# Moving the second expert bias out of the per-block down projection into a final gates-times-bias product accumulated in PSUM with the scattered rows

A Trainium2 kernel in raw Bass, reviewed for correctness before it was run.

## The reference

~~~python
import math
import jax, jax.numpy as jnp
from jax import lax
import numpy as np
D_MODEL = 1024
BATCH = 1
SEQ = 512
DEPTH = 1
CHUNK = 64
N_META = 16
Q_BLOCK = 128
HEAD_DIM = 64
H_SB = 8
H_DIFF = 4
D_SB = H_SB * HEAD_DIM
D_DIFF = H_DIFF * 2 * HEAD_DIM
D_MIX = D_SB + D_DIFF
D_IN = 3 * D_SB + 3 * D_DIFF
N_BUCKETS = 32
MAX_DISTANCE = 128
N_EXPERTS = 32
TOP_K = 4
D_FF = D_MODEL
SWIGLU_ALPHA = 1.702
SWIGLU_LIMIT = 7.0
EXPERT_BLOCK = 128
NORM_EPS = 1e-6
SUBLN_EPS = 1e-5
NEG_BIG = -1e30
kernel_name = "hymba_stickbreak_diffattn_gptoss_moe"
def rmsnorm(x, g, eps=NORM_EPS):
    xf = x.astype(jnp.float32)
    y = xf * lax.rsqrt(jnp.mean(xf * xf, axis=-1, keepdims=True) + eps)
    return (y * g.astype(jnp.float32)).astype(x.dtype)
def chunk_id(pos):
    return jnp.where(pos < N_META, 0, 1 + (pos - N_META) // CHUNK)
def chunk_end(p):
    return N_META if p < N_META else N_META + CHUNK * (1 + (p - N_META) // CHUNK)
def t5_bucket(rel):
    half = N_BUCKETS // 2
    max_exact = half // 2
    ret = jnp.where(rel > 0, half, 0)
    n = jnp.abs(rel)
    nf = jnp.maximum(n, 1).astype(jnp.float32)
    large = max_exact + (jnp.log(nf / max_exact) / math.log(MAX_DISTANCE / max_exact)
                         * (half - max_exact)).astype(jnp.int32)
    large = jnp.minimum(large, half - 1)
    return ret + jnp.where(n < max_exact, n, large)
def stick_breaking_attention(q, k, v):
    Lp = q.shape[1]
    scale = HEAD_DIM ** -0.5
    outs = []
    for start in range(0, Lp, Q_BLOCK):
        stop = start + Q_BLOCK
        z = jnp.einsum('bqhd,bkhd->bhqk', q[:, start:stop], k[:, :stop]).astype(jnp.float32) * scale
        qpos = start + jnp.arange(Q_BLOCK)
        kpos = jnp.arange(stop)
        earlier = kpos[None, :] < qpos[:, None]
        log_stay = jnp.where(earlier, jax.nn.log_sigmoid(-z), 0.0)
        between = lax.cumsum(log_stay, axis=3, reverse=True) - log_stay
        w = jnp.where(earlier, jnp.exp(jax.nn.log_sigmoid(z) + between), 0.0)
        outs.append(jnp.einsum('bhqk,bkhd->bqhd', w.astype(v.dtype), v[:, :stop]))
    return jnp.concatenate(outs, axis=1)
def differential_attention(q, k, v, rel_bias, lam, subln_gain, lambda_init):
    B_, Lp = q.shape[0], q.shape[1]
    scale = HEAD_DIM ** -0.5
    outs = []
    for start in range(0, Lp, Q_BLOCK):
        stop = start + Q_BLOCK
        kend = min(Lp, chunk_end(stop - 1))
        z = jnp.einsum('bqhd,bkhd->bhqk', q[:, start:stop], k[:, :kend]).astype(jnp.float32) * scale
        z = z.reshape(B_, H_DIFF, 2, Q_BLOCK, kend)
        qpos = start + jnp.arange(Q_BLOCK)
        kpos = jnp.arange(kend)
        bias = jnp.transpose(rel_bias[t5_bucket(kpos[None, :] - qpos[:, None])], (2, 0, 1))
        visible = chunk_id(kpos)[None, :] <= chunk_id(qpos)[:, None]
        z = jnp.where(visible, z + bias.astype(jnp.float32)[None, :, None], NEG_BIG)
        p = jax.nn.softmax(z, axis=-1)
        a = p[:, :, 0] - lam * p[:, :, 1]
        outs.append(jnp.einsum('bhqk,bkhe->bqhe', a.astype(v.dtype), v[:, :kend]))
    o = jnp.concatenate(outs, axis=1)
    return rmsnorm(o, subln_gain, SUBLN_EPS) * (1.0 - lambda_init)
def clamped_swiglu(hu):
    gate, lin = hu[..., :D_FF], hu[..., D_FF:]
    gate = jnp.minimum(gate, SWIGLU_LIMIT)
    lin = jnp.clip(lin, -SWIGLU_LIMIT, SWIGLU_LIMIT)
    return gate * jax.nn.sigmoid(SWIGLU_ALPHA * gate) * (lin + 1.0)
def moe(h, w_router, b_router, w1, b1, w2, b2):
    D_ = h.shape[-1]
    xf = h.reshape(-1, D_)
    T = xf.shape[0]
    logits = (xf @ w_router).astype(jnp.float32) + b_router.astype(jnp.float32)
    top_val, top_idx = lax.top_k(logits, TOP_K)
    gates = jax.nn.softmax(top_val, axis=-1)
    A = T * TOP_K
    flat_e = top_idx.reshape(-1)
    flat_tok = jnp.repeat(jnp.arange(T, dtype=jnp.int32), TOP_K)
    flat_g = gates.reshape(-1)
    order = jnp.argsort(flat_e)
    se, stok, sg = flat_e[order], flat_tok[order], flat_g[order]
    counts = jnp.bincount(flat_e, length=N_EXPERTS)
    starts = jnp.cumsum(counts) - counts
    padded = (counts + EXPERT_BLOCK - 1) // EXPERT_BLOCK * EXPERT_BLOCK
    pad_end = jnp.cumsum(padded)
    pad_start = pad_end - padded
    pos = pad_start[se] + jnp.arange(A) - starts[se]
    n_blocks = -(-A // EXPERT_BLOCK) + N_EXPERTS
    buf_tok = jnp.zeros((n_blocks * EXPERT_BLOCK,), jnp.int32).at[pos].set(stok)
    buf_g = jnp.zeros((n_blocks * EXPERT_BLOCK,), jnp.float32).at[pos].set(sg)
    blk_e = jnp.minimum(jnp.searchsorted(pad_end, jnp.arange(n_blocks) * EXPERT_BLOCK, side='right'),
                        N_EXPERTS - 1)
    def expert_block(args):
        tok, e = args
        xb = xf[tok]
        act = clamped_swiglu(xb @ w1[e] + b1[e])
        return act @ w2[e] + b2[e]
    y = lax.map(expert_block, (buf_tok.reshape(n_blocks, EXPERT_BLOCK), blk_e))
    y = y.reshape(-1, D_).astype(jnp.float32) * buf_g[:, None]
    out = jax.ops.segment_sum(y, buf_tok, num_segments=T)
    return out.astype(h.dtype).reshape(h.shape)
def setup_inputs(seed: int = 0) -> dict:
    key = jax.random.key(seed)
    ks = jax.random.split(key, 20)
    f32 = jnp.float32
    nrm = lambda k, shape, s: jax.random.normal(k, shape, f32) * s
    return {
        "x": nrm(ks[0], (BATCH, SEQ, D_MODEL), 1.0),
        "meta_tokens": nrm(ks[1], (N_META, D_MODEL), 1.0),
        "rel_bias": nrm(ks[2], (N_BUCKETS, H_DIFF), 0.3),
        "attn_norm": 1.0 + nrm(ks[3], (DEPTH, D_MODEL), 0.02),
        "w_in": nrm(ks[4], (DEPTH, D_MODEL, D_IN), D_MODEL ** -0.5),
        "w_out": nrm(ks[5], (DEPTH, D_MIX, D_MODEL), D_MIX ** -0.5),
        "lambda_q1": nrm(ks[6], (DEPTH, HEAD_DIM), 0.1),
        "lambda_k1": nrm(ks[7], (DEPTH, HEAD_DIM), 0.1),
        "lambda_q2": nrm(ks[8], (DEPTH, HEAD_DIM), 0.1),
        "lambda_k2": nrm(ks[9], (DEPTH, HEAD_DIM), 0.1),
        "subln_gain": 1.0 + nrm(ks[10], (DEPTH, 2 * HEAD_DIM), 0.02),
        "ffn_norm": 1.0 + nrm(ks[11], (DEPTH, D_MODEL), 0.02),
        "w_router": nrm(ks[12], (DEPTH, D_MODEL, N_EXPERTS), D_MODEL ** -0.5),
        "b_router": nrm(ks[13], (DEPTH, N_EXPERTS), 0.01),
        "w1": nrm(ks[14], (DEPTH, N_EXPERTS, D_MODEL, 2 * D_FF), D_MODEL ** -0.5),
        "b1": nrm(ks[15], (DEPTH, N_EXPERTS, 2 * D_FF), 0.01),
        "w2": nrm(ks[16], (DEPTH, N_EXPERTS, D_FF, D_MODEL), D_FF ** -0.5),
        "b2": nrm(ks[17], (DEPTH, N_EXPERTS, D_MODEL), 0.01),
        "final_norm": 1.0 + nrm(ks[18], (D_MODEL,), 0.02),
    }
def reference(x, meta_tokens, rel_bias, attn_norm, w_in, w_out, lambda_q1, lambda_k1,
              lambda_q2, lambda_k2, subln_gain, ffn_norm, w_router, b_router, w1, b1, w2, b2,
              final_norm):
    B_, S_ = x.shape[0], x.shape[1]
    meta = jnp.broadcast_to(meta_tokens[None].astype(x.dtype), (B_, N_META, D_MODEL))
    h = jnp.concatenate([meta, x], axis=1)
    L = S_ + N_META
    Lp = -(-L // Q_BLOCK) * Q_BLOCK
    split_at = [int(c) for c in np.cumsum([D_SB, D_SB, D_SB, D_DIFF, D_DIFF])]
    for layer in range(DEPTH):
        lambda_init = 0.8 - 0.6 * math.exp(-0.3 * layer)
        n = rmsnorm(h, attn_norm[layer])
        proj = jnp.pad(n @ w_in[layer], ((0, 0), (0, Lp - L), (0, 0)))
        sb_q, sb_k, sb_v, df_q, df_k, df_v = jnp.split(proj, split_at, axis=-1)
        sb_shape = (B_, Lp, H_SB, HEAD_DIM)
        o_sb = stick_breaking_attention(sb_q.reshape(sb_shape), sb_k.reshape(sb_shape),
                                        sb_v.reshape(sb_shape))
        lam = (jnp.exp(jnp.sum(lambda_q1[layer].astype(jnp.float32) * lambda_k1[layer].astype(jnp.float32)))
               - jnp.exp(jnp.sum(lambda_q2[layer].astype(jnp.float32) * lambda_k2[layer].astype(jnp.float32)))
               + lambda_init)
        o_df = differential_attention(df_q.reshape(B_, Lp, 2 * H_DIFF, HEAD_DIM),
                                      df_k.reshape(B_, Lp, 2 * H_DIFF, HEAD_DIM),
                                      df_v.reshape(B_, Lp, H_DIFF, 2 * HEAD_DIM),
                                      rel_bias, lam, subln_gain[layer], lambda_init)
        mix = jnp.concatenate([o_sb.reshape(B_, Lp, D_SB), o_df.reshape(B_, Lp, D_DIFF)], axis=-1)[:, :L]
        h = h + mix @ w_out[layer]
        h = h + moe(rmsnorm(h, ffn_norm[layer]), w_router[layer], b_router[layer],
                    w1[layer], b1[layer], w2[layer], b2[layer])
    h = rmsnorm(h, final_norm)
    return h[:, N_META:]
_drawn_inputs = setup_inputs
def setup_inputs(seed=0):
    import zlib
    import numpy as np
    out = dict(_drawn_inputs(seed))
    spreads = {}
    factors = {'lambda_k2': 4.229, 'b1': 8.0, 'b2': 8.0, 'final_norm': 2.905}
    for name, (base, spread) in spreads.items():
        noise = np.random.default_rng([zlib.crc32(name.encode()), seed]).standard_normal(out[name].shape)
        drawn = base * np.exp(spread * noise) if base else spread * noise
        out[name] = __import__('jax').numpy.asarray(drawn.astype(out[name].dtype))
    for name, factor in factors.items():
        out[name] = (out[name] * factor).astype(out[name].dtype)
    return out
~~~

## The kernel before

This version passed the check below.

Parts that the change does not touch are left out, as marked.

~~~python
import numpy as np
import concourse.bass as bass
from concourse import mybir
from contextlib import ExitStack
F32 = mybir.dt.float32
BF16 = mybir.dt.bfloat16
I32 = mybir.dt.int32
U32 = mybir.dt.uint32
ACT = mybir.ActivationFunctionType
ALU = mybir.AluOpType
AX = mybir.AxisListType
P = 128
D = 1024
KT = D // P
T = 512
TT = T // P
META = 16
NKEY = META + T
HD = 64
HS, HF = 8, 4
NE, TOPK = 32, 4
SLOTS = 32
Q = P // SLOTS
QD = D // Q
THR = T // SLOTS
AHEAD = 64
MAXBLK = (T * TOPK + NE * (SLOTS - 1)) // SLOTS
NG = MAXBLK + 7
CH = 8192
WID = [META + P * (t + 1) for t in range(TT)]
ZW = sum(WID)
HALVES = ((3, 0), (2, 1))
HW = ZW // 2
ROUNDS = HS
REL0 = NKEY - 1
NREL = 656
NEG, FAR = -1e30, 3e38
LAMBDA_INIT = 0.2
HID_LIMIT, HID_ALPHA = 7.0, 1.702
STRIDE = 17
C_ID, C_SLOT, C_EXP, C_D, C_B, C_R, C_CM, C_CA = 0, 128, 160, 161, 162, 163, 164, 165
NCA = 166
T_IE, T_IG, T_THR = 0, 32, 32 + NG
T_PL = T_THR + THR
NCT = T_PL + NE
B_MASK, B_TRI, B_ONE, B_TOK = 0, 128, 256, 384
NCB = 384 + 12
# ... lines 48 to 92 left out
def build(nc, I, out):
    ctx = ExitStack()
    with ctx:
        def sb(name, shape, dt=F32):
            return ctx.enter_context(nc.sbuf_tensor("sb_" + name, shape, dt))
        def sem(name):
            return ctx.enter_context(nc.semaphore(name))
        btab = nc.dram_tensor("btab", [HF, P, NREL], F32, kind="Internal")
        xfd = nc.dram_tensor("xfd", [Q * T + P, QD], F32, kind="Internal").ap()
        acc = nc.dram_tensor("accd", [T + SLOTS, D], F32, kind="Internal").ap()
# ... lines 103 to 130 left out
        ssd, rinvd, nxd, nyd = (dif[:, ofs + i * HF * TT:ofs + (i + 1) * HF * TT] for i in range(4))
        ofs += 4 * HF * TT
        losc = dif[:, ofs:ofs + 2 * HF * META]
        ofs += 2 * HF * META
        assert ofs <= CH
        fgain = arena[:, 0:D]
        fh = arena[:, D:5 * D].rearrange("p (t d) -> p t d", t=TT)
        fsq = arena[:, 5 * D:9 * D].rearrange("p (t d) -> p t d", t=TT)
        fg = arena[:, 9 * D:13 * D].rearrange("p (t d) -> p t d", t=TT)
        wo = slot(2)
        o = 3 * CH
        qs = arena[:, o:o + 4 * T].rearrange("p (f q) -> p f q", f=4)
        o += 4 * T
        qd = arena[:, o:o + 4 * T].rearrange("p (f q) -> p f q", f=4)
        o += 4 * T
        zmask = [arena[:, o + i * ZW:o + (i + 1) * ZW] for i in range(2)]
        assert o + 2 * ZW <= 4 * CH
        res = arena[:, 4 * CH - TT * D:4 * CH].rearrange("p (t d) -> p t d", t=TT)
        o = 4 * CH
# ... lines 150 to 170 left out
        lg = left[:, 288:320]
        v8 = left[:, 320:328]
        i8f = left[:, 328:332]
        e4 = left[:, 332:336]
        oh = left[:, 336:464].rearrange("p (k e) -> p k e", k=TOPK)
        ohg = left[:, 464:592].rearrange("p (k e) -> p k e", k=TOPK)
        gd = left[:, 592:624]
        gr = left[:, 624:656]
        rt = left[:, 656:664]
        work = sb("work", [P, 5 * 512])
        def turned(o):
            return work[:, o:o + QD].rearrange("p (j n) -> p j n", j=2)
        def pairs(rows, j):
            return rows.rearrange("p (n j) -> p j n", j=2)[:, j, :]
        xg = [work[:, 0:QD], work[:, QD:2 * QD]]
        xT = turned(2 * QD)
        gat = [work[:, 3 * QD:4 * QD], work[:, 4 * QD:5 * QD]]
        actT = turned(5 * QD)
        yb = [work[b * SLOTS:(b + 1) * SLOTS, 6 * QD:10 * QD] for b in range(2)]
# ... lines 190 to 212 left out
        ee = hot[:, 14:15].bitcast(BF16)
        later, at = (hot[:, 16 + i * NE // 2:16 + (i + 1) * NE // 2].bitcast(BF16) for i in range(2))
        erep = hot[:, 64:64 + P // 2].bitcast(BF16)
        cin = hot[:, 64 + P // 2:64 + P // 2 + NG // 2].bitcast(BF16)
        keyd, onesf, junk = (hot[:, 192 + i * NE:192 + (i + 1) * NE] for i in range(3))
        assert o + 2 * NREL <= 5 * 512
        later1, strib, onesb = cb[:, B_MASK:B_MASK + P], cb[:, B_TRI:B_TRI + P], cb[:, B_ONE:B_ONE + P]
        ca = sb("ca", [P, NCA])
        ident = ca[:, C_ID:C_ID + P]
        ball = sb("ball", [P, 3 * D], BF16)
        g6 = sb("g6", [P, TT, NE, 6], BF16)
        osq = sb("osq", [P, P])[:, :]
        g6c = sb("g6c", [P, TT, 6], BF16)
        rk = sb("rk", [P, TT, NE])
        slots = sb("slots", [P, TT, P], BF16)
        selb = sb("selb", [P, 2, SLOTS], BF16)
        egf = sb("egf", [P, NG])
        b64 = sb("b64", [P, NG])
        gates = sb("gates", [P, NG])
# ... lines 232 to 245 left out
        PS = ctx.enter_context(nc.psum_tensor("PS", [P, 8, 512], F32))
        PF = PS[:, :, :].rearrange("p b n -> p (b n)")
# ... lines 248 to 271 left out
        xf_out = [sem(f"xf_out{t}") for t in range(TT)]
        h_out, xfT_done, xfT_ready = sem("h_out"), sem("xfT_done"), sem("xfT_ready")
        lg_done, e4_in, e4_ready, msk_ready = sem("lg_done"), sem("e4_in"), sem("e4_ready"), sem("msk_ready")
        rank_done, nb_ready, bs_done, cmp_ready = sem("rank_done"), sem("nb_ready"), sem("bs_done"), sem("cmp_ready")
        tab_done, tab_ready = sem("tab_done"), sem("tab_ready")
        code_ready, codes_done, place_ready, places_done = (sem("code_ready"), sem("codes_done"), sem("place_ready"),
                                                          sem("places_done"))
        gather_turn, scatter_turn, idx_kept = sem("gather_turn"), sem("scatter_turn"), sem("idx_kept")
        added = sem("added")
        w1_full = [[sem(f"w1_full{par}{c}") for c in range(4)] for par in range(2)]
        w2_full = [[sem(f"w2_full{par}{c}") for c in range(2)] for par in range(2)]
        slots_ready, list_done, list_step, list_ready = (sem("slots_ready"), sem("list_done"),
                                                         sem("list_step"), sem("list_ready"))
        xg_in = [sem("xg_in0"), sem("xg_in1")]
        xT_done, xT_ready, sel_ready = sem("xT_done"), sem("xT_ready"), sem("sel_ready")
        up_done, y_done = sem("up_done"), sem("y_done")
        w1_read, w2_read = sem("w1_read"), sem("w2_read")
        gat_ready, sig_ready, hid_step, act_ready = sem("gat_ready"), sem("sig_ready"), sem("hid_step"), sem("act_ready")
        actT_done, actT_ready, y_ready, y_out = sem("actT_done"), sem("actT_ready"), sem("y_ready"), sem("y_out")
# ... lines 291 to 295 left out
        EARLY = 8
# ... lines 297 to 300 left out
        PSTEPS = KT * (len(units) - EARLY)
# ... lines 302 to 307 left out
        FIRST_SCORES = 20
        FILL = 2
        MT = (1, 2, 3, 4)
# ... lines 311 to 318 left out
        def _(sp):
            sp.dma_start(mx, I["meta_tokens"]).then_inc(meta_in, 16)
            sp.dma_start(gain, I["attn_norm"].to_broadcast([P, D])).then_inc(gain_in, 16)
            for t in range(TT):
                sp.dma_start(h[:, t, :], I["x"][t * P:(t + 1) * P, :]).then_inc(x_in[t], 16)
            sp.dma_start(gcol, I["subln_gain"].rearrange("a p -> p a")).then_inc(lam_in, 16)
            for j, n in enumerate(("lambda_q1", "lambda_k1", "lambda_q2", "lambda_k2")):
# ... lines 326 to 343 left out
            for t in range(TT):
                sp.dma_start(res[:, t, :], I["x"][t * P:(t + 1) * P, :]).then_inc(x_in[t], 16)
            wo_load(1)
            sp.wait_ge(stick_ready, ROUNDS)
# ... lines 348 to 367 left out
            sp.dma_start(acc[T:T + SLOTS, :], res[0:SLOTS, 0, :]).then_inc(h_out, 16)
            sp.dma_start(xfd[Q * T:Q * T + P, :], stage[1][:, 0:QD]).then_inc(xf_out[TT - 1], 16)
            for c in range(2):
                sp.dma_start(w2d(0, c), w2v(0, c)).then_inc(w2_full[0][c], 16)
            sp.wait_ge(h_out, 16 * (TT + 1))
            for t in range(TT):
                sp.wait_ge(xf_out[t], 32 if t == TT - 1 else 16)
            sp.wait_ge(tab_ready, 1)
            sp.wait_ge(xg_in[0], 16)
            w1_load(1, 1)
            w1_load(1, 3)
            for c in range(2):
                sp.dma_start(w2d(1, c), w2v(1, c)).then_inc(w2_full[1][c], 16)
            with sp.Fori(1, NE // 2) as i:
                for par in range(2):
                    e = sp.value_load(order[0:1, bass.ds(2 * i + par, 1)], min_val=0, max_val=NE - 1)
                    last = sp.value_load(btabi[0:1, bass.ds(2 * i + (par - 2), 1)], min_val=1, max_val=MAXBLK)
                    for c in range(4):
                        sp.wait_ge(w1_read, 4 * last + c)
                        sp.dma_start(w1t(par)[:, 2 * c:2 * c + 2, :],
                                     I["w1"][bass.ds(e, 1), c * QD:(c + 1) * QD, :]
                                     .rearrange("e (p j) n -> p (e j) n", j=2)).then_inc(w1_full[par][c], 16)
                    for c in range(2):
                        sp.wait_ge(w2_read if c == 0 else y_done, last)
                        sp.dma_start(w2d(par, c),
                                     I["w2"][bass.ds(e, 1), 2 * c * QD:2 * (c + 1) * QD, :]
                                     .rearrange("e (c p j) n -> p (e c) j n", c=2, j=2)).then_inc(w2_full[par][c], 16)
            nb = sp.value_load(btabi[0:1, NE - 1:NE], min_val=1, max_val=MAXBLK)
            sp.wait_ge(up_done, nb)
            sp.dma_start(fgain, I["final_norm"].to_broadcast([P, D])).then_inc(acc_in, 16)
            sp.wait_ge(y_out, nb * 16)
            for t in range(TT):
                sp.dma_start(fh[:, t, :], acc[t * P:(t + 1) * P, :]).then_inc(x_in[t], 16)
            for t in range(TT):
                sp.wait_ge(fin_odd if t % 2 else fin_ready, t // 2 + 1)
                sp.dma_start(out[t * P:(t + 1) * P, :], fg[:, t, :]).then_inc(out_out, 16)
            sp.wait_ge(out_out, 16 * TT)
        @block.gpsimd
        def _(pool):
            step = Steps(pool, pool_step)
            pool.dma_start(cstage, I["cb"]).then_inc(cb_in, 16)
            zero = Steps(pool, zeros_ready)
            zero(nc.gpsimd.memset(arena[:, 3 * CH + 8 * T:3 * CH + 8 * T + 2 * ZW], 0.0))
            pool.wait_ge(consts_ready, 2)
            for half, tiles in enumerate(HALVES):
                for s in range(2):
                    for end in (WID[tiles[0]], HW):
                        zero(nc.gpsimd.tensor_copy(zmask[half][:, s * HW + end - P:s * HW + end], later1))
            step(nc.gpsimd.memset(ball[:, :], 0.0))
            low = ball[0:NE, :]
            for c in range(3):
                src = I["b1"][:, c * D:(c + 1) * D] if c < 2 else I["b2"]
                pool.dma_start(bchunk, src).then_inc(bch_in, 16)
                pool.wait_ge(bch_in, 16 * (c + 1))
                cols = slice(c * D, (c + 1) * D)
                step(nc.gpsimd.tensor_copy(low[:, cols], bchunk))
                step(nc.gpsimd.tensor_tensor(bchunk, bchunk, low[:, cols], ALU.subtract))
                step(nc.gpsimd.tensor_copy(mid, bchunk))
                step(nc.gpsimd.tensor_copy(ball[NE:2 * NE, cols], mid))
                step(nc.gpsimd.tensor_tensor(bchunk, bchunk, mid, ALU.subtract))
                step(nc.gpsimd.tensor_copy(ball[2 * NE:3 * NE, cols], bchunk))
            nc.gpsimd.memset(ones1, 1.0).then_inc(ball_ready, 1)
            pool.wait_ge(ball_ready, 1)
            pool.wait_ge(bias_in, 16)
            nc.gpsimd.memset(bias[0:HD, :, NKEY - HD:NKEY], -NEG).then_inc(masked, 1)
            pool.wait_ge(masked, 1)
            pool.wait_ge(proj_done, EARLY)
# ... lines 435 to 438 left out
            def gather(n, b):
                if not (isinstance(n, int) and n == 0):
                    pool.wait_ge(gather_turn, n)
                pool.wait_ge(list_ready, n + 1)
                nc.gpsimd.tensor_tensor(sm[:, 36:37], ones1, ones1, ALU.mult).then_inc(gather_turn, 1)
                pool.indirect_dma_start(out=xg[b], out_offset=None, in_=xfd, in_offset=bass.IndirectOffsetOnAxis(
                    ap=gidx[:, b:b + 1], axis=0)).then_inc(xg_in[b], 16)
            def scatter(n, b):
                pool.wait_ge(scatter_turn, n + 1)
                pool.wait_ge(y_ready, 5 * n + 5)
                nc.gpsimd.tensor_tensor(sm[:, 37:38], ones1, ones1, ALU.mult).then_inc(scatter_turn, 1)
                pool.indirect_dma_start(out=acc, out_offset=bass.IndirectOffsetOnAxis(
                    ap=sidc[0:SLOTS, b:b + 1], axis=0), in_=yb[b], in_offset=None,
                    compute_op=ALU.add).then_inc(y_out, 16)
            pool.wait_ge(tab_ready, 1)
            nb = pool.value_load(btabi[0:1, NE - 1:NE], min_val=1, max_val=MAXBLK)
# ... lines 455 to 461 left out
            pool.wait_ge(h_out, 16 * (TT + 1))
            nc.gpsimd.tensor_tensor(sm[:, 37:38], ones1, ones1, ALU.mult).then_inc(scatter_turn, 1)
            nc.gpsimd.tensor_tensor(sm[:, 21:22], ones1, ones1, ALU.mult).then_inc(added, 2)
            scatter(0, 0)
            with pool.Fori(0, MAXBLK // 2) as i:
                for b in range(2):
                    g = 2 * i + (1 + b)
                    with pool.If(g < nb):
# ... lines 470 to 472 left out
                        pool.wait_ge(y_out, g * 16)
                        nc.gpsimd.tensor_tensor(sm[:, 21:22], ones1, ones1, ALU.mult).then_inc(added, 1)
                        scatter(g, 1 - b)
                    pool.nop()
# ... lines 477 to 480 left out
        def _(act):
            step = Steps(act, act_step)
            def rsqrt(src, y, n, eps):
                rows = slice(0, src.shape[0])
                step(nc.scalar.activation(y, src, ACT.Ln, scale=1.0 / n, bias=eps[rows]))
# ... lines 486 to 492 left out
            def nT_copy(i):
# ... lines 494 to 497 left out
                act.activation(nT[:, :, c0:c0 + rows].rearrange("p (b k) n -> p b k n", b=2),
                               PS[:, s:s + 2, :].rearrange("p b (k n) -> p b k n", k=4)[:, :, :, 0:rows],
                               ACT.Copy).then_inc(nT_ready, 1)
            act.wait_ge(eps_ready, 3)
            for i in range(5):
                rows = META if i == 0 else P
                act.wait_ge(meta_in if i == 0 else x_in[i - 1], 16)
                if i == 4:
                    act.wait_ge(ss_done, 1)
                act.activation(PS[0:rows, 2 * (i % 4):2 * (i % 4) + 2, :],
                               srcs[i].rearrange("p (b n) -> p b n", b=2), ACT.Square,
                               accum_out=ss[0:rows, i:i + 1]).then_inc(ss_done, 1)
            act.wait_ge(ss_done, 5)
            rsqrt(ss, rinv, D, eps6)
# ... lines 512 to 547 left out
            for r in range(ROUNDS):
# ... lines 549 to 553 left out
                act.wait_ge(tp_done, 4 * r + 1)
                act.activation(wTx[:, 0:4, :], turned(5 * r), ACT.Copy).then_inc(wa_ready, 1)
                if r + 1 < ROUNDS:
                    stick_take(r + 1)
                else:
                    act.preload_act_table_set("natural_log_exp_and_others")
                act.wait_ge(tp_done, 4 * r + 2)
                act.activation(wTx[:, 4:6, :], turned(5 * r + 1)[:, 0:2, :], ACT.Copy).then_inc(wa_ready, 1)
                upto = EARLY + place_of(r, 3) // KT
                query_copies(done, upto)
                done = upto
                act.wait_ge(tp_done, 4 * r + 4)
                if r == 0:
                    act.wait_ge(zeros_ready, 10)
                act.activation(wTm[0:META, :, :], turned(5 * r + 3)[0:META, :, :], ACT.Copy).then_inc(wa_ready, 1)
                act.wait_ge(pv_done, r + 1)
                low, high = sorted(HALVES[r % 2])
                act.activation(qs[:, r // 2, :].rearrange("p (t q) -> p t q", q=P)[:, low:high + 1:high - low, :],
                               turned(5 * r + 4)[:, 0:2, :], ACT.Copy).then_inc(stick_ready, 1)
            query_copies(done, len(units))
            def diff_exp(i):
                w = META + P * (i % TT + 1)
                act.wait_ge(sc_ready, 2 * i + 2)
                for s in range(2):
                    sc = scb[i % 4][:, s, 0:w]
                    act.activation(sc, sc, ACT.Exp, scale=-1.0, bias=nmd[:, i % 4, s:s + 1],
                                   accum_out=rsd[:, i % 4, s:s + 1]).then_inc(p_ready, 1)
            def diff_copies(i):
                t = i % TT
                act.wait_ge(aT_done, i + 1)
                act.activation(aTb[i % 2][:, 0:t + 1, :],
                               PS[:, 4, 0:(t + 1) * P].rearrange("p (b q) -> p b q", q=P),
                               ACT.Copy).then_inc(aTx_ready, 1)
            def diff_squares(i):
                act.wait_ge(o_kept, i + 1)
                if i >= 1:
                    act.wait_ge(osq_done, i)
                act.activation(osq, oall[:, i, :], ACT.Square,
                               accum_out=ssd[:, i:i + 1]).then_inc(osq_done, 1)
            act.wait_ge(lo_done, 2)
            act.activation(losc, PS[:, 5, 0:2 * HF * META], ACT.Copy).then_inc(lo_ready, 1)
            for i in range(3):
                diff_exp(i)
# ... lines 597 to 612 left out
            for t in range(TT):
# ... lines 614 to 618 left out
                act.activation(stT[t % 2].rearrange("p (b k) n -> p b k n", b=2),
                               PS[:, 4:6, :].rearrange("p b (k n) -> p b k n", k=4),
                               ACT.Copy).then_inc(xfT_ready, 1)
                if t + 1 < TT:
                    token_norm(t + 1)
# ... lines 624 to 626 left out
            def xT_copy(n, b):
                act.wait_ge(xT_done, n + 1)
                act.activation(xT, PS[:, 7, 0:QD].rearrange("p (j n) -> p j n", j=2), ACT.Copy)\
                    .then_inc(xT_ready, 1)
            def sigmoid(n, b):
                act.wait_ge(gat_ready, n + 1)
                act.activation(PS[:, 2 + b, 0:QD], gat[b], ACT.Sigmoid, scale=HID_ALPHA).then_inc(sig_ready, 1)
            act.wait_ge(tab_ready, 1)
            nb = act.value_load(btabi[0:1, NE - 1:NE], min_val=1, max_val=MAXBLK)
            xT_copy(0, 0)
            sigmoid(0, 0)
            xT_copy(1, 1)
            with act.Fori(0, (MAXBLK + 1) // 2) as i:
                for b in range(2):
                    g = 2 * i + b
                    with act.If(g < nb):
                        act.preload_act_table(ACT.Sigmoid)
                        act.wait_ge(actT_done, g + 1)
                        act.activation(actT, PS[:, 6, 0:QD].rearrange("p (j n) -> p j n", j=2), ACT.Copy)\
                            .then_inc(actT_ready, 1)
                        with act.If(g + 1 < nb):
                            sigmoid(g + 1, 1 - b)
                        act.nop()
                        xT_copy(g + 2, b)
                    act.nop()
            act.preload_act_table_set("natural_log_exp_and_others")
            for u in (0, 2):
                for t in (u, u + 1):
                    act.wait_ge(x_in[t], 48)
                    act.activation(fsq[:, t, :], fh[:, t, :], ACT.Square, accum_out=ss[:, t:t + 1]).then_inc(fin_sq, 1)
                act.wait_ge(fin_sq, u + 2)
                rsqrt(ss[:, u:u + 2], rinv[:, u:u + 2], D, eps6)
            for u in (0, 2):
                act.wait_ge(fin_root, u // 2 + 1)
                act.activation(fg[:, u + 1, :], fg[:, u + 1, :], ACT.Copy, scale=rinv[:, u + 1:u + 2])\
                    .then_inc(fin_odd, 1)
        @block.vector
        def _(dve):
            step = Steps(dve, dve_step)
            nc.vector.memset(eps6, 1e-6).then_inc(eps_ready, 1)
            nc.vector.memset(eps5, 1e-5).then_inc(eps_ready, 1)
            nc.vector.memset(ss, 1.0).then_inc(eps_ready, 1)
            nc.vector.memset(tot, 1.0).then_inc(w1_read, 3)
            def rsqrt(src, y, n, eps, ready, count):
                rows = slice(0, src.shape[0])
                dve.wait_ge(ready, count)
# ... lines 673 to 675 left out
                step(nc.vector.tensor_tensor(y, y, ny[rows], ALU.mult))
            def rsqrt_units(src, y, nx, ny, n, eps, ready, count):
                dve.wait_ge(ready, count)
                step(nc.vector.tensor_scalar(nx, src, 1.0 / n, eps, ALU.mult, ALU.add))
# ... lines 680 to 685 left out
            dve.wait_ge(ca_in, 32)
            nc.vector.tensor_copy(identb, ident).then_inc(consts_ready, 1)
            dve.wait_ge(consts_ready, 2)
            srcs = [mx] + [h[:, t, :] for t in range(TT)]
# ... lines 690 to 707 left out
            def kept_copies(u0, u1):
                for u in range(u0, u1):
# ... lines 710 to 714 left out
                    if g in (1, 4):
                        ft = f + (0 if g == 1 else 4)
                        nc.vector.tensor_copy(kT[:, ft, :].rearrange("p (b n) -> p b n", b=2),
                                              PS[:, b:b + 2, 0:NKEY // 2]).then_inc(kv_ready, 1)
                        continue
                    c0 = 0 if g == 2 else 512
# ... lines 721 to 761 left out
            def scores(i):
# ... lines 763 to 782 left out
                for s in range(2):
                    nc.vector.tensor_tensor_reduce(
                        scb[c][:, s, lo:w], PS[:, n + s, 0:w - lo], bt[:, lo:w], 1.0,
                        nmd[:, c, 2 + s:3 + s] if lo else FAR,
                        ALU.add, ALU.min, nmd[:, c, s:s + 1]).then_inc(sc_ready, 1)
            def difference(i):
                w = META + P * (i % TT + 1)
# ... lines 790 to 807 left out
            def half_rows(m):
                t, n = m % TT, m // TT
                dve.wait_ge(half_done, m + 1)
                dve.wait_ge(x_in[t], 32)
                part = res[:, t, n * 512:(n + 1) * 512]
                nc.vector.tensor_tensor(part, PS[:, 5, :], part, ALU.add).then_inc(half_kept, 1)
            scores(0)
            scores(1)
# ... lines 816 to 839 left out
            def token_rows(t):
                for n in range(2):
                    dve.wait_ge(op_done, 2 * t + n + 1)
                    nc.vector.tensor_tensor(res[:, t, n * 512:(n + 1) * 512], PS[:, (2 * t + n) % 4, :],
                                            res[:, t, n * 512:(n + 1) * 512], ALU.add).then_inc(h_ready, 1)
                rsqrt(ss[:, t:t + 1], rinv[:, t:t + 1], D, 1e-6, rinv_ready, 2 + t + 1)
                if t == 0:
# ... lines 847 to 850 left out
            for t in range(TT):
# ... lines 852 to 860 left out
                nc.vector.tensor_scalar(ntop[:, 0:1], v8[:, 0:1], -1.0, None, ALU.mult).then_inc(e4_in, 1)
                ie = ct[:, T_IE:T_IE + NE].unsqueeze(1).to_broadcast([P, TOPK, NE])
                step(nc.vector.tensor_tensor(oh, i8f.unsqueeze(2).to_broadcast([P, TOPK, NE]), ie, ALU.is_equal))
                step(nc.vector.tensor_reduce(gr, oh.rearrange("p k e -> p e k"), AX.X, ALU.add))
                nc.vector.tensor_copy(msk[:, t, :], gr).then_inc(msk_ready, 1)
                dve.wait_ge(e4_ready, t + 1)
                step(nc.vector.reciprocal(rt[:, 0:1], tot))
                step(nc.vector.tensor_scalar(e4, e4, rt[:, 0:1], None, ALU.mult))
                step(nc.vector.tensor_tensor(ohg, e4.unsqueeze(2).to_broadcast([P, TOPK, NE]), oh, ALU.mult))
                step(nc.vector.tensor_reduce(gd, ohg.rearrange("p k e -> p e k"), AX.X, ALU.add))
                step(nc.vector.tensor_copy(g6[:, t, :, 0], gd))
                step(nc.vector.tensor_tensor(gd, gd, g6[:, t, :, 0], ALU.subtract))
                step(nc.vector.tensor_copy(g6[:, t, :, 1], gd))
                step(nc.vector.tensor_tensor(gd, gd, g6[:, t, :, 1], ALU.subtract))
                step(nc.vector.tensor_copy(g6[:, t, :, 2], gd))
                step(nc.vector.tensor_copy(
                    g6[:, t, :, 3:6],
                    cb[:, B_TOK + 3 * t:B_TOK + 3 * t + 3].unsqueeze(1).to_broadcast([P, NE, 3])))
            step(nc.vector.memset(onesf, 1.0))
            dve.wait_ge(rank_done, 2)
            for t in range(TT):
# ... lines 882 to 890 left out
            step(nc.vector.tensor_scalar(code, nblk, ca[0:NE, C_CM:C_CM + 1], ca[0:NE, C_CA:C_CA + 1],
                                         ALU.mult, ALU.add))
            nc.vector.tensor_scalar(keyd, ident[0:NE, 0:NE], code, None, ALU.mult).then_inc(code_ready, 1)
            step(nc.vector.tensor_copy(nb2[:, 0:1], nblk))
            step(nc.vector.tensor_copy(nb2[:, 1:2], onesb[0:NE, 0:1]))
# ... lines 896 to 900 left out
            step(nc.vector.scalar_tensor_tensor(junk, ie0, rank, ct[0:NE, T_PL:T_PL + NE], ALU.is_equal, ALU.mult,
                                                accum_out=place))
            nc.vector.tensor_scalar(keyd, ident[0:NE, 0:NE], place, None, ALU.mult).then_inc(place_ready, 1)
            step(nc.vector.tensor_scalar(at, ie0, place, None, ALU.is_equal))
            dve.wait_ge(places_done, 1)
# ... lines 906 to 911 left out
            step(nc.vector.tensor_scalar(cin, ct[0:NE, T_IG:T_IG + NG], ends[:, 1:2], None, ALU.is_ge))
            nc.vector.tensor_tensor(cin, cin, cmp, ALU.subtract).then_inc(cmp_ready, 1)
            dve.wait_ge(tab_done, 1)
            step(nc.vector.tensor_copy(egf[:, :], PS[:, 5, 256:256 + NG]))
# ... lines 916 to 922 left out
            step(nc.vector.tensor_copy(btabi[:, :], PS[0:1, 4, 0:NE]))
            nc.vector.memset(nx, 0.0).then_inc(tab_ready, 1)
            def selector(n, b):
                nc.vector.tensor_scalar(selb[:, b, :], ca[:, C_EXP:C_EXP + 1].to_broadcast([P, SLOTS]),
# ... lines 927 to 939 left out
            def slot_rows(n, b, r):
# ... lines 941 to 947 left out
                nc.vector.tensor_scalar(c6[:, 7:8], c6[:, 5:6], ca[:, C_D:C_D + 1], ca[:, C_B:C_B + 1],
                                        ALU.mult, ALU.add).then_inc(list_step, 1)
                nc.vector.tensor_scalar(c6[:, 8:9], c6[:, 5:6], ca[:, C_R:C_R + 1], ca[:, C_R:C_R + 1],
                                        ALU.mult, ALU.subtract).then_inc(list_step, 1)
                nc.vector.tensor_scalar(gates[:, bass.ds(n, 1)], c6[:, 0:1], c6[:, 1:2], c6[:, 2:3],
                                        ALU.add, ALU.add).then_inc(list_step, 1)
                dve.wait_ge(list_step, 5 * n + 5)
                nc.vector.tensor_scalar(gidx[:, b:b + 1], c6[:, 6:7], float(Q), c6[:, 7:8], ALU.mult, ALU.add)\
# ... lines 956 to 958 left out
            def hidden(n, b):
# ... lines 960 to 963 left out
                dve.wait_ge(sig_ready, n + 1)
                nc.vector.tensor_tensor(gat[b], gat[b], PS[:, 2 + b, 0:QD], ALU.mult).then_inc(hid_step, 1)
                dve.wait_ge(hid_step, 2 * n + 2)
                nc.vector.scalar_tensor_tensor(gat[b], lin, 1.0, gat[b], ALU.add, ALU.mult).then_inc(act_ready, 1)
            def outputs(n, b):
                dve.wait_ge(y_done, n + 1)
# ... lines 970 to 992 left out
                    with dve.If(g < nb):
                        with dve.If(g + 1 < nb):
                            hidden(g + 1, 1 - b)
                        dve.nop()
                        slot_rows(g + 4, b, i + 2)
                        slot_list(g + 5)
                        outputs(g, b)
                        selector(g + 2, b)
                    dve.nop()
            dve.wait_ge(acc_in, 16)
            for u in (0, 2):
                for t in (u, u + 1):
                    dve.wait_ge(x_in[t], 48)
                    nc.vector.tensor_tensor(fg[:, t, :], fh[:, t, :], fgain, ALU.mult).then_inc(fin_gain, 1)
            for u in (0, 2):
                rsqrt_units(ss[:, u:u + 2], rinv[:, u:u + 2], nx5[:, u:u + 2], ny5[:, u:u + 2], D, 1e-6,
                            rinv_ready, 2 + TT + 1 + u // 2)
                dve.wait_ge(fin_gain, u + 2)
                nc.vector.tensor_scalar(nx5[:, 4:5], rinv[:, u:u + 1], 1.0, None, ALU.mult).then_inc(fin_root, 1)
                nc.vector.tensor_scalar(fg[:, u, :], fg[:, u, :], rinv[:, u:u + 1], None, ALU.mult)\
                    .then_inc(fin_ready, 1)
        @block.tensor
        def _(pe):
# ... lines 1016 to 1028 left out
            for b in range(2):
                mm(PS[0:HF, b, 0:328], rs[0:NE, 0:HF], hot[:, b * 328:(b + 1) * 328],
                   start=True, stop=True).then_inc(brow_mm, 1)
            pe.wait_ge(brow_ready, 2)
            def project(k0, k1):
# ... lines 1034 to 1062 left out
            def stick_scores(r):
# ... lines 1064 to 1075 left out
                if r >= 1:
                    pe.wait_ge(sg_ready, 2 * r)
                part(0, True).then_inc(zlo_done, 1)
                part(1, False)
                part(0, False).then_inc(z_done, 1)
                pe.wait_ge(zlo_done, r + 1)
                part(1, True).then_inc(z_done, 1)
            def crossed(r):
                tiles = HALVES[r % 2]
# ... lines 1085 to 1286 left out
            pe.wait_ge(code_ready, 1)
            mm(PS[0:NE, 7, 0:NE], onesf, keyd, start=True, stop=True).then_inc(codes_done, 1)
            pe.wait_ge(place_ready, 1)
            mm(PS[0:NE, 7, 0:NE], onesf, keyd, start=True, stop=True).then_inc(places_done, 1)
            pe.wait_ge(nb_ready, 1)
            mm(PS[0:NE, 7, 0:2], later, nb2, start=True, stop=True).then_inc(bs_done, 1)
            pe.wait_ge(cmp_ready, 1)
            mm(PS[:, 5, 0:NG], onesb[0:NE, :], cmp, start=True, stop=True)
            mm(PS[:, 5, 128:128 + NG], nbrep, cmp, start=True, stop=True)
            mm(PS[:, 5, 256:256 + NG], erep, cin, start=True, stop=True)
            mm(PS[0:1, 4, 0:NE], ee[:, 1:2], at, start=True, stop=True)
            mm(PS[0:1, 4, NE:2 * NE], ee[:, 0:1], at, start=True, stop=True).then_inc(tab_done, 1)
            def turn_x(n, b, r):
                pe.wait_ge(xg_in[b], r * 16 + 16)
# ... lines 1301 to 1310 left out
            def places_of(n):
                both = pe.value_load(ptab[0:1, n:n + 1] if isinstance(n, int) else ptab[0:1, bass.ds(n, 1)],
                                     min_val=0, max_val=AHEAD * NE + NE)
                return both % AHEAD, both // AHEAD
            def group(c):
                return slice(c * SLOTS, (c + 1) * SLOTS)
            def up(g, at_place, par, b):
# ... lines 1318 to 1337 left out
                    up(g, at_place, 1, b)
                pe.nop()
            def down(g, at_place, par):
                w = w2t(par)
                for k in range(KT):
                    if k % 4 == 0:
                        pe.wait_ge(w2_full[par][k // 4], (at_place // 2) * 16 + 16)
                    for n in range(Q):
                        last = mm(PS[group(n), 4, 0:QD], actT[:, k % 2, group(k // 2)],
                                  w[:, k, n * QD:(n + 1) * QD], start=False, stop=k == KT - 1)
                    if k == 3:
                        last.then_inc(w2_read, 1)
                last.then_inc(y_done, 1)
            def finish_block(g, at_place, par, b, i):
                pe.wait_ge(act_ready, g + 1)
                for j in range(2):
                    last = nc.tensor.transpose(PS[:, 6, j * P:(j + 1) * P], pairs(gat[b], j), ident)
                last.then_inc(actT_done, 1)
                turn_x(g + 2, b, i + 1)
                slot_product(g + 4)
                pe.wait_ge(sel_ready, g + 2)
                for n in range(Q):
                    mm(PS[group(n), 4, 0:QD], selb[:, b, :], ball[:, 2 * D + n * QD:2 * D + (n + 1) * QD],
                       start=True, stop=False)
                pe.wait_ge(actT_ready, g + 1)
                down(g, at_place, par)
            pe.wait_ge(tab_ready, 1)
            nb = pe.value_load(btabi[0:1, NE - 1:NE], min_val=1, max_val=MAXBLK)
            slot_product(0)
            turn_x(0, 0, 0)
            slot_product(1)
            pe.wait_ge(list_ready, 2)
            slot_product(2)
            pe.wait_ge(xT_ready, 1)
            up(0, 0, 0, 0)
            turn_x(1, 1, 0)
            slot_product(3)
            up_of(1, places_of(1)[0], 1)
            with pe.Fori(0, (MAXBLK + 1) // 2) as i:
                for b in range(2):
                    g = 2 * i + b
                    with pe.If(g < nb):
                        here, following = places_of(g)
                        with pe.If(here % 2 == 0):
                            finish_block(g, here, 0, b, i)
                        with pe.Else():
                            finish_block(g, here, 1, b, i)
                        pe.nop()
                        with pe.If(g + 2 < nb):
                            up_of(g + 2, following, b)
                        pe.nop()
                    pe.nop()
def kernel(**inputs):
    import concourse.bacc as bacc
    from concourse.bass_utils import run_bass_kernel_spmd
    a, ct, b, hot = shape_constants()
    arrays = {}
    for name, value in inputs.items():
        value = np.ascontiguousarray(value)
        if name in ("x", "w_in", "w_out", "w_router", "w1", "b1", "w2", "b2"):
            value = value[0]
        if name == "final_norm":
# ... lines 1400 to 1403 left out
    aps = {n[3:]: nc.dram_tensor(n, v.shape, F32, kind="ExternalInput").ap() for n, v in arrays.items()}
    out = nc.dram_tensor("out", (T, D), F32, kind="ExternalOutput").ap()
# ... lines 1406 to 1409 left out
~~~

## The change

The change takes b2 out of the expert block loop. The fp32 gates of every token are kept in `gk` and transposed once into `gT`. At the end, `gT` times b2 opens an accumulation in all eight PSUM banks, and an identity matmul adds the rows read back from `acc`. The final norm then reads those sums from PSUM, which saves four bias matmuls per block and the bf16 split of b2.

~~~diff
--- before.py
+++ after.py
@@ -136,8 +136,9 @@
         fgain = arena[:, 0:D]
         fh = arena[:, D:5 * D].rearrange("p (t d) -> p t d", t=TT)
         fsq = arena[:, 5 * D:9 * D].rearrange("p (t d) -> p t d", t=TT)
         fg = arena[:, 9 * D:13 * D].rearrange("p (t d) -> p t d", t=TT)
+        fb2 = arena[0:NE, 13 * D:14 * D]
         wo = slot(2)
         o = 3 * CH
         qs = arena[:, o:o + 4 * T].rearrange("p (f q) -> p f q", f=4)
         o += 4 * T
@@ -176,8 +177,9 @@
         ohg = left[:, 464:592].rearrange("p (k e) -> p k e", k=TOPK)
         gd = left[:, 592:624]
         gr = left[:, 624:656]
         rt = left[:, 656:664]
+        gk = arena[:, o - HF * NKEY:o - HF * NKEY + P].rearrange("p (t e) -> p t e", t=TT)
         work = sb("work", [P, 5 * 512])
         def turned(o):
             return work[:, o:o + QD].rearrange("p (j n) -> p j n", j=2)
         def pairs(rows, j):
@@ -218,9 +220,10 @@
         assert o + 2 * NREL <= 5 * 512
         later1, strib, onesb = cb[:, B_MASK:B_MASK + P], cb[:, B_TRI:B_TRI + P], cb[:, B_ONE:B_ONE + P]
         ca = sb("ca", [P, NCA])
         ident = ca[:, C_ID:C_ID + P]
-        ball = sb("ball", [P, 3 * D], BF16)
+        ball = sb("ball", [P, 2 * D], BF16)
+        gT = sb("gT", [NE, T])
         g6 = sb("g6", [P, TT, NE, 6], BF16)
         osq = sb("osq", [P, P])[:, :]
         g6c = sb("g6c", [P, TT, 6], BF16)
         rk = sb("rk", [P, TT, NE])
@@ -277,8 +280,10 @@
         code_ready, codes_done, place_ready, places_done = (sem("code_ready"), sem("codes_done"), sem("place_ready"),
                                                           sem("places_done"))
         gather_turn, scatter_turn, idx_kept = sem("gather_turn"), sem("scatter_turn"), sem("idx_kept")
         added = sem("added")
+        gk_ready, gT_done, gT_ready = sem("gk_ready"), sem("gT_done"), sem("gT_ready")
+        b2_in, rows_over, copies_over, sum_done = sem("b2_in"), sem("rows_over"), sem("copies_over"), sem("sum_done")
         w1_full = [[sem(f"w1_full{par}{c}") for c in range(4)] for par in range(2)]
         w2_full = [[sem(f"w2_full{par}{c}") for c in range(2)] for par in range(2)]
         slots_ready, list_done, list_step, list_ready = (sem("slots_ready"), sem("list_done"),
                                                          sem("list_step"), sem("list_ready"))
@@ -373,8 +378,9 @@
             for t in range(TT):
                 sp.wait_ge(xf_out[t], 32 if t == TT - 1 else 16)
             sp.wait_ge(tab_ready, 1)
             sp.wait_ge(xg_in[0], 16)
+            sp.wait_ge(gT_done, 1)
             w1_load(1, 1)
             w1_load(1, 3)
             for c in range(2):
                 sp.dma_start(w2d(1, c), w2v(1, c)).then_inc(w2_full[1][c], 16)
@@ -393,8 +399,9 @@
                                      I["w2"][bass.ds(e, 1), 2 * c * QD:2 * (c + 1) * QD, :]
                                      .rearrange("e (c p j) n -> p (e c) j n", c=2, j=2)).then_inc(w2_full[par][c], 16)
             nb = sp.value_load(btabi[0:1, NE - 1:NE], min_val=1, max_val=MAXBLK)
             sp.wait_ge(up_done, nb)
+            sp.dma_start(fb2, I["b2"]).then_inc(b2_in, 16)
             sp.dma_start(fgain, I["final_norm"].to_broadcast([P, D])).then_inc(acc_in, 16)
             sp.wait_ge(y_out, nb * 16)
             for t in range(TT):
                 sp.dma_start(fh[:, t, :], acc[t * P:(t + 1) * P, :]).then_inc(x_in[t], 16)
@@ -414,11 +421,10 @@
                     for end in (WID[tiles[0]], HW):
                         zero(nc.gpsimd.tensor_copy(zmask[half][:, s * HW + end - P:s * HW + end], later1))
             step(nc.gpsimd.memset(ball[:, :], 0.0))
             low = ball[0:NE, :]
-            for c in range(3):
-                src = I["b1"][:, c * D:(c + 1) * D] if c < 2 else I["b2"]
-                pool.dma_start(bchunk, src).then_inc(bch_in, 16)
+            for c in range(2):
+                pool.dma_start(bchunk, I["b1"][:, c * D:(c + 1) * D]).then_inc(bch_in, 16)
                 pool.wait_ge(bch_in, 16 * (c + 1))
                 cols = slice(c * D, (c + 1) * D)
                 step(nc.gpsimd.tensor_copy(low[:, cols], bchunk))
                 step(nc.gpsimd.tensor_tensor(bchunk, bchunk, low[:, cols], ALU.subtract))
@@ -632,8 +638,10 @@
                 act.wait_ge(gat_ready, n + 1)
                 act.activation(PS[:, 2 + b, 0:QD], gat[b], ACT.Sigmoid, scale=HID_ALPHA).then_inc(sig_ready, 1)
             act.wait_ge(tab_ready, 1)
             nb = act.value_load(btabi[0:1, NE - 1:NE], min_val=1, max_val=MAXBLK)
+            act.wait_ge(gT_done, 1)
+            act.activation(gT[:, :], PS[0:NE, 0, :], ACT.Copy).then_inc(gT_ready, 1)
             xT_copy(0, 0)
             sigmoid(0, 0)
             xT_copy(1, 1)
             with act.Fori(0, (MAXBLK + 1) // 2) as i:
@@ -649,12 +657,14 @@
                         act.nop()
                         xT_copy(g + 2, b)
                     act.nop()
             act.preload_act_table_set("natural_log_exp_and_others")
+            act.activation(sm[:, 20:21], ones1, ACT.Copy).then_inc(copies_over, 1)
             for u in (0, 2):
                 for t in (u, u + 1):
-                    act.wait_ge(x_in[t], 48)
-                    act.activation(fsq[:, t, :], fh[:, t, :], ACT.Square, accum_out=ss[:, t:t + 1]).then_inc(fin_sq, 1)
+                    act.wait_ge(sum_done, t + 1)
+                    act.activation(fsq[:, t, :].rearrange("p (b n) -> p b n", b=2), PS[:, 2 * t:2 * t + 2, :],
+                                   ACT.Square, accum_out=ss[:, t:t + 1]).then_inc(fin_sq, 1)
                 act.wait_ge(fin_sq, u + 2)
                 rsqrt(ss[:, u:u + 2], rinv[:, u:u + 2], D, eps6)
             for u in (0, 2):
                 act.wait_ge(fin_root, u // 2 + 1)
@@ -866,11 +876,13 @@
                 dve.wait_ge(e4_ready, t + 1)
                 step(nc.vector.reciprocal(rt[:, 0:1], tot))
                 step(nc.vector.tensor_scalar(e4, e4, rt[:, 0:1], None, ALU.mult))
                 step(nc.vector.tensor_tensor(ohg, e4.unsqueeze(2).to_broadcast([P, TOPK, NE]), oh, ALU.mult))
-                step(nc.vector.tensor_reduce(gd, ohg.rearrange("p k e -> p e k"), AX.X, ALU.add))
-                step(nc.vector.tensor_copy(g6[:, t, :, 0], gd))
-                step(nc.vector.tensor_tensor(gd, gd, g6[:, t, :, 0], ALU.subtract))
+                nc.vector.tensor_reduce(gk[:, t, :], ohg.rearrange("p k e -> p e k"), AX.X, ALU.add)\
+                    .then_inc(gk_ready, 1)
+                dve.wait_ge(gk_ready, t + 1)
+                step(nc.vector.tensor_copy(g6[:, t, :, 0], gk[:, t, :]))
+                step(nc.vector.tensor_tensor(gd, gk[:, t, :], g6[:, t, :, 0], ALU.subtract))
                 step(nc.vector.tensor_copy(g6[:, t, :, 1], gd))
                 step(nc.vector.tensor_tensor(gd, gd, g6[:, t, :, 1], ALU.subtract))
                 step(nc.vector.tensor_copy(g6[:, t, :, 2], gd))
                 step(nc.vector.tensor_copy(
@@ -998,13 +1010,14 @@
                         slot_list(g + 5)
                         outputs(g, b)
                         selector(g + 2, b)
                     dve.nop()
+            nc.vector.memset(nx, 0.0).then_inc(rows_over, 1)
             dve.wait_ge(acc_in, 16)
-            for u in (0, 2):
-                for t in (u, u + 1):
-                    dve.wait_ge(x_in[t], 48)
-                    nc.vector.tensor_tensor(fg[:, t, :], fh[:, t, :], fgain, ALU.mult).then_inc(fin_gain, 1)
+            for t in range(TT):
+                dve.wait_ge(fin_sq, t + 1)
+                nc.vector.tensor_tensor(fg[:, t, :].rearrange("p (b n) -> p b n", b=2), PS[:, 2 * t:2 * t + 2, :],
+                                        fgain.rearrange("p (b n) -> p b n", b=2), ALU.mult).then_inc(fin_gain, 1)
             for u in (0, 2):
                 rsqrt_units(ss[:, u:u + 2], rinv[:, u:u + 2], nx5[:, u:u + 2], ny5[:, u:u + 2], D, 1e-6,
                             rinv_ready, 2 + TT + 1 + u // 2)
                 dve.wait_ge(fin_gain, u + 2)
@@ -1343,9 +1356,9 @@
                     if k % 4 == 0:
                         pe.wait_ge(w2_full[par][k // 4], (at_place // 2) * 16 + 16)
                     for n in range(Q):
                         last = mm(PS[group(n), 4, 0:QD], actT[:, k % 2, group(k // 2)],
-                                  w[:, k, n * QD:(n + 1) * QD], start=False, stop=k == KT - 1)
+                                  w[:, k, n * QD:(n + 1) * QD], start=k == 0, stop=k == KT - 1)
                     if k == 3:
                         last.then_inc(w2_read, 1)
                 last.then_inc(y_done, 1)
             def finish_block(g, at_place, par, b, i):
@@ -1355,18 +1368,20 @@
                 last.then_inc(actT_done, 1)
                 turn_x(g + 2, b, i + 1)
                 slot_product(g + 4)
                 pe.wait_ge(sel_ready, g + 2)
-                for n in range(Q):
-                    mm(PS[group(n), 4, 0:QD], selb[:, b, :], ball[:, 2 * D + n * QD:2 * D + (n + 1) * QD],
-                       start=True, stop=False)
                 pe.wait_ge(actT_ready, g + 1)
                 down(g, at_place, par)
             pe.wait_ge(tab_ready, 1)
             nb = pe.value_load(btabi[0:1, NE - 1:NE], min_val=1, max_val=MAXBLK)
             slot_product(0)
+            pe.wait_ge(gk_ready, TT)
+            for t in range(TT):
+                last = nc.tensor.transpose(PS[0:NE, 0, t * P:(t + 1) * P], gk[:, t, :], ident)
+            last.then_inc(gT_done, 1)
             turn_x(0, 0, 0)
             slot_product(1)
+            pe.wait_ge(gT_ready, 1)
             pe.wait_ge(list_ready, 2)
             slot_product(2)
             pe.wait_ge(xT_ready, 1)
             up(0, 0, 0, 0)
@@ -1386,8 +1401,22 @@
                         with pe.If(g + 2 < nb):
                             up_of(g + 2, following, b)
                         pe.nop()
                     pe.nop()
+            pe.wait_ge(b2_in, 16)
+            for t in range(TT):
+                if t == 2:
+                    pe.wait_ge(rows_over, 1)
+                    pe.wait_ge(copies_over, 1)
+                for n in range(2):
+                    mm(PS[:, 2 * t + n, :], gT[:, t * P:(t + 1) * P], fb2[:, n * 512:(n + 1) * 512],
+                       start=True, stop=False, skip_group_check=True)
+            for t in range(TT):
+                pe.wait_ge(x_in[t], 48)
+                for n in range(2):
+                    last = mm(PS[:, 2 * t + n, :], ident, fh[:, t, n * 512:(n + 1) * 512],
+                              start=False, stop=True, skip_group_check=True)
+                last.then_inc(sum_done, 1)
 def kernel(**inputs):
     import concourse.bacc as bacc
     from concourse.bass_utils import run_bass_kernel_spmd
     a, ct, b, hot = shape_constants()
~~~

## The check

The check is the build for the chip, then a run in the instruction-level simulator with its race detector on. The run must end, and the outputs must be finite and agree with the reference within bounds. The ways it can end:

A. it passes
B. a data race: two accesses to the same memory (SBUF, PSUM or DRAM) that nothing orders, a PSUM bank conflict among them
C. a semaphore race: a wait that different increments can meet, or an increment or clear that is not ordered with a wait and can change what the wait sees
D. deadlock or hang: instructions wait on each other for ever, whether the build finds the cycle, the simulator stops, or the run times out
E. NaN or inf turns up in an output or on the way
F. wrong values: finite, but they differ from the reference by more than the check allows
G. a read of memory that was never written or still holds another tile's data, or an access out of bounds
H. the build refuses the kernel: no space, an operand or instruction that the hardware rules do not allow, or a check of the builder such as low-precision accumulation
I. the chip stops the program with an error

## The review, before the run

**Bank 4 in the block loop.** The bias matmuls that opened the accumulation are gone, and `down` now opens it with `start=k == 0`. The four `n` groups write four different 32-partition quadrants. The Trainium skill's PSUM page says a start clears bits per bank and quadrant, so one group's start leaves the others alone. The bank is rewritten while DVE may still be reading the previous block. `pe.wait_ge(sel_ready, g + 2)` was kept: that count needs `selector(g+1)`, which DVE issues after `outputs(g-1)`. Safe.

**`gk` placement.** It takes 128 columns at `o - HF * NKEY`, apparently the start of the dead `bias` table just below `left`. DVE finished reading `bias` earlier in its own program. The next overwrite should be the `w2d(1, c)` load, held by the new `sp.wait_ge(gT_done, 1)`. `w2d(0, c)` is loaded without that wait, so `gk` must not lie in its buffer; to lie in that of `w2d(1, c)` it must be past 5*CH. The allocation lines are not shown. An fp32 `kT` needs 8*528 = 4224 columns and `v` at least 4096. Together they are 8320 > 8192, so `bias` would fall in the sixth slot. This placement deserves the least trust.

**`gT` through bank 0.** PE waits `tab_ready`, so DVE's earlier reads of banks 0 to 3 are over. It then waits `gk_ready` for TT and writes four [32,128] transposes. ACT copies after `gT_done`. PE waits `gT_ready` before `up(0, 0, 0, 0)` can write bank 0. No cycle: PE reaches the transposes after `slot_product(0)`, which SP's `xg_in[0]` wait already required.

**Final banks 0–3.** These are written after `b2_in` with no wait on DVE or ACT. The last `finish_block` waited `act_ready` for nb. That covers DVE's reads of the up results and of the sigmoid banks. ACT's sigmoid runs only for blocks below nb. Safe.

**Final banks 4–7.** `outputs`, `slot_rows`, the actT copy and the surplus `xT_copy(g + 2, b)` run in the DVE and ACT loops. `rows_over` and `copies_over` come from later instructions on those in-order engines, and PE waits for both at `t == 2`. The loop already relies on this ordering through `sel_ready`.

**`fb2`, `fh`, `fg`, `fsq`.** `fb2` is 13D..14D, past `fg`, in the first w1 buffer. SP loads it after `up_done` reaches nb, the same guard as `fgain`. `fsq` is reached through `sum_done`, and `fg` after `acc_in`. No overlaps.

**Counts.** `x_in[t]` gets h, res and fh, so 48 is right on PE. `sum_done` rises once per tile and ACT waits t+1. DVE waits `fin_sq` t+1, so it reads two banks only after ACT has finished with them. PE works on other banks by then. ACT's first `rsqrt` needs nothing that DVE issues after `rows_over`, so there is no deadlock.

**Accumulation.** The K=32 matmul covers 128 partitions by 512 columns with start. The identity matmul then adds. Nothing else writes these banks between. All eight groups stay open, each in a bank of its own, with `skip_group_check=True` set. The fp32 operands share start partition 0.

**Values.** `gk` sums already normalised gates by natural expert index, matching b2's rows. Column `t * P + p` of `gT` is the token of row p in `fh[:, t, :]`. Removing b2 from the block rows and adding gate times b2 once is the same sum.

**Space.** `ball` loses 2048 bytes per partition and `gT` takes 2048. There are seven more semaphores.

**Smaller doubts.** `sm[:, 20:21]` must be free scratch. No hidden wait may expect `bch_in` at 48. `mm` must pass `skip_group_check` on. `ones1` reaches ACT ordered through the gather, PE and `xT_done`.

Chances: A 81%, B 7%, C 1%, D 2%, E 1%, F 3%, G 1%, H 3%, I 1%.

Forecast: A

## The result

The version passed the check. It also gave the right result on a Trainium2 chip.

## An earlier try

An earlier version of this change failed with a data race:

~~~text
RaceCondition: Single-core race (core 0)
WRITE(sb_arena) without proper synchronization with prior op READ(sb_arena) which is PE instruction #957, but this WRITE is only synchronized with PE instructions through #956. The current op is SDMA packets on HWDGE queue of SP (qSPDynamicHW) engines 0,1,2,3,4,5,6,7,8,9,10,11,12,13,14,15 (#49 on engine 0).
Prior Instruction I-3525 :  PE Matmult wait:S[gk_ready]>=4 out=[dt.float32@PS_set:[[4096, 32], [1, 128]]] in=[dt.float32@sb_ca_set:[[166, 128], [1, 128]], dt.float32@sb_arena_set+46336:[[49152, 128], [1, 32]]] start_tensor_calc=True stop_tensor_calc=True is_transpose=True tile_size=(128, 32) tile_position=(0, 0) 
Current Instruction I-126 :  SP DMACopy out=[dt.float32@sb_arena_set+45056:[[49152, 128], [2048, 2], [1, 2048]]] in=[dt.float32@in_w2_set+1572864:[[2048, 128], [262144, 2], [1, 2048]]] queue=qSPDynamicHW mode=Copy oob_is_err=True cce_op=AluOpType.bypass single_packet=False ant_dge_precooked=True  update:S[w2_full11]+=16
~~~

From that version to this one:

~~~diff
--- before.py
+++ after.py
@@ -373,18 +373,19 @@
             sp.dma_start(acc[T:T + SLOTS, :], res[0:SLOTS, 0, :]).then_inc(h_out, 16)
             sp.dma_start(xfd[Q * T:Q * T + P, :], stage[1][:, 0:QD]).then_inc(xf_out[TT - 1], 16)
             for c in range(2):
                 sp.dma_start(w2d(0, c), w2v(0, c)).then_inc(w2_full[0][c], 16)
             sp.wait_ge(h_out, 16 * (TT + 1))
             for t in range(TT):
                 sp.wait_ge(xf_out[t], 32 if t == TT - 1 else 16)
             sp.wait_ge(tab_ready, 1)
             sp.wait_ge(xg_in[0], 16)
+            sp.wait_ge(gT_done, 1)
             w1_load(1, 1)
             w1_load(1, 3)
             for c in range(2):
                 sp.dma_start(w2d(1, c), w2v(1, c)).then_inc(w2_full[1][c], 16)
             with sp.Fori(1, NE // 2) as i:
                 for par in range(2):
                     e = sp.value_load(order[0:1, bass.ds(2 * i + par, 1)], min_val=0, max_val=NE - 1)
                     last = sp.value_load(btabi[0:1, bass.ds(2 * i + (par - 2), 1)], min_val=1, max_val=MAXBLK)
                     for c in range(4):
~~~

## Which parts matter

Each of these was run through the same check:

- the change without its part at lines 636 to 872 (from `xT_copy(0, 0)`) of the kernel before: deadlocked ("DeadlockException: Deadlock detected! / simulate(): machine quiescent with 37 timeline(s) still parked — deadlock: /   core 0 I-124: parked on SemWait { wait: SyncWait { sync_type: semaphore, id: 199, ant_name: Some("gT_done"), wait_mode: sem_ge_imm, wait_value: Some(1), wait_reg: None }, receive_overhead_ns: 0 }")
- the change without its part at lines 1359 to 1390 (from `for n in range(Q):`) of the kernel before: was refused by the build ("IndexError: slice (Some(2048), Some(2304), None) for dimension 1 is out of range [0, 2048] for [128, 2048] /   line 1419, in kernel: build(nc, aps, out) /   line 1027, in build: @block.tensor")

## Why

The riskiest place is `gk` in the arena, and the earlier try decides it. That run failed on a write to `sb_arena_set+45056` with `[2048, 2], [1, 2048]`, which is columns 45056 to 49151. The write updates `S[w2_full11]`, so it is the second chunk of `w2d(1, c)`. The read it raced with was a PE transpose of 32 columns from 46336, carrying `S[gk_ready]>=4`. The wait `pe.wait_ge(gk_ready, TT)` stands directly before the loop of transposes, so this should be the first of the four. On that count `gk` occupies columns 46336 to 46463, inside the load's range.

The report says the write was synchronized "only" through PE #956, while the read was #957. This fits the code. SP waited for `xg_in[0]`, the gather for that waits for `list_ready`, and the list needs `slot_product(0)`. In PE's order the transposes come after `slot_product(0)`, so none of SP's waits reached them. The line `sp.wait_ge(gT_done, 1)` does. `last.then_inc(gT_done, 1)` sits on the fourth transpose, and matmuls complete in program order, so one increment covers all four reads. That line is the whole difference from the failing version.

The line must also not close a cycle. In SP's order, the wait comes after `sp.wait_ge(xg_in[0], 16)` and before `w1_load(1, 1)`. In PE's order, the transposes come after `slot_product(0)` and before `turn_x(0, 0, 0)` and the first `up`. So PE needs nothing from the loads that SP holds back. Had the transposes, together with ACT's wait for `gT_done` and PE's wait for `gT_ready`, stood after `up_of(1, places_of(1)[0], 1)`, PE could have waited for weights of the second buffer while SP waited for PE. That is not run.

The run without the part from `xT_copy(0, 0)` fits the chain. That part holds the DVE line that increments `gk_ready`, and ACT's own wait for `gT_done`. By the code, PE passes `slot_product(0)` and then stops at `pe.wait_ge(gk_ready, TT)`. SP, past `xg_in[0]`, stops at `gT_done`. The message names an instruction parked on `gT_done` for 1. SP is the only waiter for it left in that version.

The run without the part from `for n in range(Q):` kept the bias matmuls of `finish_block`. The build refused the slice 2048 to 2304 of a `[128, 2048]` tensor, which is `ball` after it lost a third of its columns. This shows only that the two edits go together. It never reached the final sum.

The other places rest on the code and on the passing run.

- In `down`, `start=k == 0` replaces the opening that the bias matmuls gave. With `start=False` kept and no opener, each block could add to the previous block's rows. Not run.
- Banks 0 to 3 of the final product are clear because the last `finish_block` waited for `act_ready` at nb.
- Banks 4 to 7 wait for `rows_over` and `copies_over`, which follow the DVE and ACT loops in those engines' order. Without them, the b2 matmuls for `t == 2` onward could meet late reads of those banks. Not run.
- `dve.wait_ge(fin_sq, t + 1)` keeps DVE out of a bank pair until ACT has squared it. Waiting for `sum_done` instead would let both engines read one bank at once. Not run.
- Values hold because `gk` sums the normalised gates by expert, and `start=True` for gates times b2 is followed by `start=False` for the identity product.

The evidence does not test `rows_over`, `copies_over`, the `fin_sq` wait or the accumulation flags one at a time. It also does not show which array lay under `gk` before, since those lines are left out.

## On a chip

A simulator pass would leave open whether the chip's hidden write bits treat the long-open groups in all eight banks as intended. Here the same version also gave the right result on a Trainium2 chip, which answers it for the run made and for nothing beyond that.

## The review in hindsight

The forecast was right. The deciding step was the `gk` paragraph. It did not stop at the table being dead. It asked what overwrites those columns next, and named "the `w2d(1, c)` load, held by the new `sp.wait_ge(gT_done, 1)`". The earlier try confirms this: the racing write was the second chunk of that load, and the wait is the only line that separates the two versions.

With the allocation lines left out, the review placed `gk` by sizes: 4224 plus 4096 columns exceed one slot of 8192, so the table "would fall in the sixth slot". The race report gives column 46336, which lies past 5*CH = 40960. The conclusion held, and saying that this placement "deserves the least trust" was well aimed.

The review also checked that the new wait could not hang, because PE reaches the transposes after a step that SP's earlier wait already needed. The run without the `gk_ready` producer parks an instruction on that very wait, which agrees with the chain as traced. The remaining steps, on banks 4 to 7 and on `fin_sq`, agree with the pass but were not tested separately. No real flaw shows.

## What to carry to other kernels

When a new value is parked in memory whose old use is over, look for the next writer of those bytes as well as the last reader. If that writer is a prefetch, its existing waits may cover only what came before the new reads, so a wait on the last new read may be needed. Then check the new wait against code order on both engines: the instruction that satisfies it must not need anything that the waiter is holding back.
